# Expert feed-forward loop: PSUM placement of the chunk results, half-slot weight fills with their semaphores, unrolled refill, and expert numbering

A Trainium2 kernel in raw Bass, reviewed for correctness before it was run.

## The reference

~~~python
import jax, jax.numpy as jnp
from jax import lax
import numpy as np
D_MODEL = 1024
BATCH = 1
SEQ = 256
DEPTH = 2
DEC_BATCH = 8
DEC_SEQ = 1
PAST_LEN = 2048
PAGE_SIZE = 128
N_EVEN = (DEPTH + 1) // 2
N_ODD = DEPTH // 2
GLA_HEADS = 4
GLA_DV = D_MODEL // 2 // GLA_HEADS
GLA_DK = GLA_DV // 2
GLA_KW = GLA_HEADS * GLA_DK
GLA_VW = GLA_HEADS * GLA_DV
GLA_GATE_RANK = 16
GLA_TAU = 16.0
GLA_CHUNK = 16
CONV_CH = D_MODEL // 2
CONV_WIDTH = 31
IN0_SIZES = (GLA_KW, GLA_KW, GLA_VW, GLA_VW, GLA_GATE_RANK, 2 * CONV_CH)
IN0_WIDTH = sum(IN0_SIZES)
MIX0_WIDTH = GLA_VW + CONV_CH
POOL_WINDOWS = (2, 4, 8, 16)
POOL_GROUPS = len(POOL_WINDOWS)
POOL_GC = D_MODEL // POOL_GROUPS
POOL_BUF = max(POOL_WINDOWS) - 1
MOE_GROUPS = 4
MOE_EXPERTS = 4
MOE_TOPK = 2
MOE_FF = 512
ALPHA = (2 * DEPTH) ** 0.25
BETA = (8 * DEPTH) ** -0.25
LN_EPS = 1e-5
kernel_name = "hybrid_gla_conformer_pool_hmoe_step"
def _standardize(x):
    xf = x.astype(jnp.float32)
    mu = jnp.mean(xf, -1, keepdims=True)
    var = jnp.mean(jnp.square(xf - mu), -1, keepdims=True)
    return ((xf - mu) * lax.rsqrt(var + LN_EPS)).astype(x.dtype)
def layer_norm(x, gain, bias):
    return _standardize(x) * gain + bias
def ada_mod(c, w, b):
    m = jax.nn.silu(c) @ w + b
    shift, scale, gate = jnp.split(m, 3, axis=-1)
    return shift[:, None], scale[:, None], gate[:, None]
def gla_recurrence(q, k, v, log_a, s0):
    B, L = q.shape[:2]
    C = min(GLA_CHUNK, L)
    pad = (-L) % C
    f32 = jnp.float32
    q, k, v, log_a = (t.astype(f32) for t in (q, k, v, log_a))
    if pad:
        pw = ((0, 0), (0, pad), (0, 0), (0, 0))
        q, k, v, log_a = (jnp.pad(t, pw) for t in (q, k, v, log_a))
    n = (L + pad) // C
    def to_chunks(t):
        return t.reshape(B, n, C, GLA_HEADS, t.shape[-1]).transpose(1, 0, 3, 2, 4)
    mask = jnp.tril(jnp.ones((C, C), dtype=bool))[:, :, None]
    def step(s, inp):
        qc, kc, vc, ac = inp
        b = jnp.cumsum(ac, axis=2)
        o_inter = jnp.einsum('bhck,bhkv->bhcv', qc * jnp.exp(b), s)
        diff = b[:, :, :, None, :] - b[:, :, None, :, :]
        dec = jnp.where(mask, jnp.exp(jnp.where(mask, diff, 0.0)), 0.0)
        att = jnp.einsum('bhtk,bhsk,bhtsk->bhts', qc, kc, dec)
        o_intra = jnp.einsum('bhts,bhsv->bhtv', att, vc)
        b_last = b[:, :, -1]
        s_new = jnp.exp(b_last)[..., None] * s + jnp.einsum(
            'bhsk,bhsv->bhkv', kc * jnp.exp(b_last[:, :, None] - b), vc)
        return s_new, o_inter + o_intra
    s_fin, o = lax.scan(step, s0.astype(f32),
                        (to_chunks(q), to_chunks(k), to_chunks(v), to_chunks(log_a)))
    o = o.transpose(1, 0, 3, 2, 4).reshape(B, n * C, GLA_HEADS, GLA_DV)[:, :L]
    return o, s_fin.astype(s0.dtype)
def mixer_even(h, s_gla, conv_buf, w_in, w_a2, b_a, gla_norm_g, conv_w, conv_b,
               conv_ln_g, conv_ln_b, w_out):
    B, L, _ = h.shape
    z = h @ w_in
    q, k, v, g, a_lr, u = jnp.split(z, np.cumsum(IN0_SIZES)[:-1].tolist(), axis=-1)
    q = q.reshape(B, L, GLA_HEADS, GLA_DK) * (GLA_DK ** -0.5)
    k = k.reshape(B, L, GLA_HEADS, GLA_DK)
    v = v.reshape(B, L, GLA_HEADS, GLA_DV)
    log_a = jax.nn.log_sigmoid((a_lr @ w_a2 + b_a).astype(jnp.float32)) / GLA_TAU
    log_a = log_a.reshape(B, L, GLA_HEADS, GLA_DK)
    o, s_new = gla_recurrence(q, k, v, log_a, s_gla)
    o = _standardize(o.astype(h.dtype)).reshape(B, L, GLA_VW) * gla_norm_g
    o = o * jax.nn.silu(g)
    ua, ug = jnp.split(u, 2, axis=-1)
    glu = ua * jax.nn.sigmoid(ug)
    full = jnp.concatenate([conv_buf.astype(glu.dtype), glu], axis=1)
    y = lax.conv_general_dilated(full, conv_w[:, None, :].astype(full.dtype), window_strides=(1,),
                                 padding='VALID', dimension_numbers=('NWC', 'WIO', 'NWC'),
                                 feature_group_count=CONV_CH) + conv_b
    y = jax.nn.silu(layer_norm(y, conv_ln_g, conv_ln_b))
    new_buf = full[:, -(CONV_WIDTH - 1):]
    return jnp.concatenate([o, y], axis=-1) @ w_out, s_new, new_buf
def mixer_odd(h, pool_buf, start_pos, w_grp, pool_scale, w_out):
    B, L, D = h.shape
    full = jnp.concatenate([pool_buf.astype(h.dtype), h], axis=1)
    cs = jnp.cumsum(full.astype(jnp.float32), axis=1)
    cs = jnp.concatenate([jnp.zeros((B, 1, D), jnp.float32), cs], axis=1)
    end = cs[:, POOL_BUF + 1:]
    pos = start_pos + jnp.arange(L)
    outs = []
    for gi, w in enumerate(POOL_WINDOWS):
        sl = slice(gi * POOL_GC, (gi + 1) * POOL_GC)
        start = cs[:, POOL_BUF + 1 - w: POOL_BUF + 1 - w + L, sl]
        cnt = jnp.minimum(w, pos + 1).astype(jnp.float32)[None, :, None]
        outs.append((end[..., sl] - start) / cnt)
    pooled = jnp.concatenate(outs, axis=-1).astype(h.dtype) - h
    mixed = jnp.einsum('blgc,gcd->blgd', pooled.reshape(B, L, POOL_GROUPS, POOL_GC), w_grp)
    mixed = mixed.reshape(B, L, D) * pool_scale
    return mixed @ w_out, full[:, -POOL_BUF:]
def hier_moe(h, w_coarse, b_coarse, w_fine, b_fine, w_gate, w_up, w_down):
    B, L, D = h.shape
    t = h.reshape(-1, D)
    pc = jax.nn.softmax((t @ w_coarse + b_coarse).astype(jnp.float32), axis=-1)
    pg, gidx = lax.top_k(pc, 1)
    fine_logits = jnp.einsum('td,gde->tge', t, w_fine) + b_fine
    fine_sel = jnp.take_along_axis(fine_logits, gidx[:, :, None], axis=1)[:, 0]
    pf = jax.nn.softmax(fine_sel.astype(jnp.float32), axis=-1)
    vals, eidx = lax.top_k(pf, MOE_TOPK)
    wts = pg * (vals / jnp.sum(vals, -1, keepdims=True))
    fine_w = jnp.sum(jax.nn.one_hot(eidx, MOE_EXPERTS) * wts[..., None], axis=1)
    comb = (jax.nn.one_hot(gidx[:, 0], MOE_GROUPS)[:, :, None] * fine_w[:, None, :]).astype(t.dtype)
    out = jnp.zeros_like(t)
    for g in range(MOE_GROUPS):
        hid = jax.nn.silu(jnp.einsum('td,edf->tef', t, w_gate[g])) * jnp.einsum('td,edf->tef', t, w_up[g])
        out = out + jnp.einsum('tef,efd->td', hid * comb[:, g, :, None], w_down[g])
    return out.reshape(B, L, D)
def trunk(x, c, s_gla, s_conv, s_pool, start_pos, p):
    new_gla, new_conv, new_pool = [], [], []
    for layer in range(DEPTH):
        i = layer // 2
        shift, scale, gate = ada_mod(c, p['w_ada'][layer, 0], p['b_ada'][layer, 0])
        h = x * (1 + scale) + shift
        if layer % 2 == 0:
            m, sg, sc = mixer_even(h, s_gla[i], s_conv[i], p['w_in_even'][i], p['w_a2'][i], p['b_a'][i],
                                   p['gla_norm_g'][i], p['conv_w'][i], p['conv_b'][i], p['conv_ln_g'][i],
                                   p['conv_ln_b'][i], p['w_out_even'][i])
            new_gla.append(sg)
            new_conv.append(sc)
        else:
            m, sp = mixer_odd(h, s_pool[i], start_pos, p['w_grp_pool'][i], p['pool_scale'][i],
                              p['w_out_odd'][i])
            new_pool.append(sp)
        x = layer_norm(ALPHA * x + (1 + gate) * m, p['ln_g'][layer, 0], p['ln_b'][layer, 0])
        shift, scale, gate = ada_mod(c, p['w_ada'][layer, 1], p['b_ada'][layer, 1])
        h = x * (1 + scale) + shift
        m = hier_moe(h, p['w_coarse'][layer], p['b_coarse'][layer], p['w_fine'][layer], p['b_fine'][layer],
                     p['w_gate'][layer], p['w_up'][layer], p['w_down'][layer])
        x = layer_norm(ALPHA * x + (1 + gate) * m, p['ln_g'][layer, 1], p['ln_b'][layer, 1])
    return x, jnp.stack(new_gla), jnp.stack(new_conv), jnp.stack(new_pool)
def setup_inputs(seed: int = 0) -> dict:
    key = jax.random.key(seed)
    ks = iter(jax.random.split(key, 40))
    nrm = lambda shape, s: jax.random.normal(next(ks), shape, jnp.float32) * s
    D = D_MODEL
    return {
        "x_prompt": nrm((BATCH, SEQ, D), 1.0),
        "x_sample": nrm((DEC_BATCH, DEC_SEQ, D), 1.0),
        "state_gla": nrm((N_EVEN, DEC_BATCH, GLA_HEADS, GLA_DK, GLA_DV), 1.0),
        "state_conv": nrm((N_EVEN, DEC_BATCH, CONV_WIDTH - 1, CONV_CH), 0.5),
        "state_pool": nrm((N_ODD, DEC_BATCH, POOL_BUF, D), 1.0),
        "c_prompt": nrm((BATCH, D), 1.0),
        "c_sample": nrm((DEC_BATCH, D), 1.0),
        "w_ada": nrm((DEPTH, 2, D, 3 * D), 0.2 * D ** -0.5),
        "b_ada": nrm((DEPTH, 2, 3 * D), 0.02),
        "ln_g": 1.0 + nrm((DEPTH, 2, D), 0.02),
        "ln_b": nrm((DEPTH, 2, D), 0.02),
        "w_in_even": nrm((N_EVEN, D, IN0_WIDTH), D ** -0.5),
        "w_a2": nrm((N_EVEN, GLA_GATE_RANK, GLA_KW), GLA_GATE_RANK ** -0.5),
        "b_a": nrm((N_EVEN, GLA_KW), 0.1),
        "gla_norm_g": 1.0 + nrm((N_EVEN, GLA_VW), 0.02),
        "conv_w": nrm((N_EVEN, CONV_WIDTH, CONV_CH), CONV_WIDTH ** -0.5),
        "conv_b": nrm((N_EVEN, CONV_CH), 0.02),
        "conv_ln_g": 1.0 + nrm((N_EVEN, CONV_CH), 0.02),
        "conv_ln_b": nrm((N_EVEN, CONV_CH), 0.02),
        "w_out_even": nrm((N_EVEN, MIX0_WIDTH, D), BETA * MIX0_WIDTH ** -0.5),
        "w_grp_pool": nrm((N_ODD, POOL_GROUPS, POOL_GC, POOL_GC), POOL_GC ** -0.5),
        "pool_scale": 1.0 + nrm((N_ODD, D), 0.1),
        "w_out_odd": nrm((N_ODD, D, D), BETA * D ** -0.5),
        "w_coarse": nrm((DEPTH, D, MOE_GROUPS), D ** -0.5),
        "b_coarse": nrm((DEPTH, MOE_GROUPS), 0.01),
        "w_fine": nrm((DEPTH, MOE_GROUPS, D, MOE_EXPERTS), D ** -0.5),
        "b_fine": nrm((DEPTH, MOE_GROUPS, MOE_EXPERTS), 0.01),
        "w_gate": nrm((DEPTH, MOE_GROUPS, MOE_EXPERTS, D, MOE_FF), D ** -0.5),
        "w_up": nrm((DEPTH, MOE_GROUPS, MOE_EXPERTS, D, MOE_FF), D ** -0.5),
        "w_down": nrm((DEPTH, MOE_GROUPS, MOE_EXPERTS, MOE_FF, D), BETA * MOE_FF ** -0.5),
    }
def reference(x_prompt, x_sample, state_gla, state_conv, state_pool, c_prompt, c_sample,
              w_ada, b_ada, ln_g, ln_b, w_in_even, w_a2, b_a, gla_norm_g, conv_w, conv_b,
              conv_ln_g, conv_ln_b, w_out_even, w_grp_pool, pool_scale, w_out_odd,
              w_coarse, b_coarse, w_fine, b_fine, w_gate, w_up, w_down):
    p = dict(w_ada=w_ada, b_ada=b_ada, ln_g=ln_g, ln_b=ln_b, w_in_even=w_in_even, w_a2=w_a2, b_a=b_a,
             gla_norm_g=gla_norm_g, conv_w=conv_w, conv_b=conv_b, conv_ln_g=conv_ln_g,
             conv_ln_b=conv_ln_b, w_out_even=w_out_even, w_grp_pool=w_grp_pool, pool_scale=pool_scale,
             w_out_odd=w_out_odd, w_coarse=w_coarse, b_coarse=b_coarse, w_fine=w_fine, b_fine=b_fine,
             w_gate=w_gate, w_up=w_up, w_down=w_down)
    z_gla = jnp.zeros((N_EVEN, BATCH) + state_gla.shape[2:], state_gla.dtype)
    z_conv = jnp.zeros((N_EVEN, BATCH) + state_conv.shape[2:], state_conv.dtype)
    z_pool = jnp.zeros((N_ODD, BATCH) + state_pool.shape[2:], state_pool.dtype)
    y_prompt, g_p, cv_p, pl_p = trunk(x_prompt, c_prompt, z_gla, z_conv, z_pool, 0, p)
    y_sample, g_s, cv_s, pl_s = trunk(x_sample, c_sample, state_gla, state_conv, state_pool, PAST_LEN, p)
    return (y_prompt, y_sample, g_p, cv_p, pl_p, g_s, cv_s, pl_s)
_drawn_inputs = setup_inputs
def setup_inputs(seed=0):
    import zlib
    import numpy as np
    out = dict(_drawn_inputs(seed))
    spreads = {}
    factors = {'gla_norm_g': 91.664,
     'conv_b': 7.001,
     'conv_ln_g': 82.606,
     'conv_ln_b': 84.382,
     'b_coarse': 8.0,
     'b_fine': 24.025}
    for name, (base, spread) in spreads.items():
        noise = np.random.default_rng([zlib.crc32(name.encode()), seed]).standard_normal(out[name].shape)
        drawn = base * np.exp(spread * noise) if base else spread * noise
        out[name] = __import__('jax').numpy.asarray(drawn.astype(out[name].dtype))
    for name, factor in factors.items():
        out[name] = (out[name] * factor).astype(out[name].dtype)
    return out
~~~

## The kernel before

This version passed the check below.

Parts that the change does not touch are left out, as marked.

~~~python
from contextlib import ExitStack
import numpy as np
import concourse.bass as bass
from concourse import mybir
F32 = mybir.dt.float32
I32 = mybir.dt.int32
BF16 = mybir.dt.bfloat16
ALU = mybir.AluOpType
ACT = mybir.ActivationFunctionType
AX_X = mybir.AxisListType.X
P = 128
D = 1024
KD = D // P
SEQ = 256
NS = 8
T = SEQ + NS
TT = 3
HEADS, DK, DV = 4, 64, 128
TAPS = 31
HIST = TAPS - 1
CC = 4
PBUF = 15
WINDOWS = (2, 4, 8, 16)
EXPERTS = 16
FF = 512
KF = FF // P
C = 32
MAXCH = EXPERTS + (2 * T) // C + 1
STEPS = (T + C - 1) // C
ALPHA = (2 * 2) ** 0.25
EPS = 1e-5
TAU = 16.0
LEVELS = 7
RAMP = 16
NONE = 8192.0
FAR = 1e30
ADA_UNITS, ADA_FRONT = 6, 4
PIECES = [(0, 0, 4), (0, 4, 6), (1, 0, 4), (1, 4, 6), (2, 0, 3), (2, 3, 4), (2, 4, 6), (3, 0, 4), (3, 4, 6)]
V_LNG, V_LNB, V_BA, V_GN, V_CB, V_CLG, V_CLB, V_PS, V_CW = 96, 128, 160, 162, 166, 170, 174, 178, 186
V_ALL = V_CW + TAPS * CC
K_ID, K_ONE, K_TRI = 0, 128, 256
K_MASK = 384
K_TOKENS = K_MASK + LEVELS * 128
K_SLOT = K_TOKENS + SEQ + 4 * NS
K_BASE = K_SLOT + C
K_NCH = K_BASE + MAXCH + 2
K_TOK = K_NCH + STEPS
K_RCNT = K_TOK + TT
K_SELB = K_RCNT + 4 * RAMP
K_SELP = K_SELB + NS * DK
K_SELC = K_SELP + 4 * NS
K_VALID = K_SELC + 2 * NS
K_DESC = K_VALID + TT
K_HEAD = K_DESC + 4
K_NONE = K_HEAD + 7
K_ALL = K_NONE + TT
NSLOT = 9
RING = 6
LATE0 = 3200
SETS = [[(4, 5, 0), (6, 7, 8), (1, 2, 3)], [(6, 7, 8), (0, 1, 2), (3, 4, 5)]]
# ... lines 61 to 73 left out
PLAN = load_plan()
SLOT = dict(PLAN)
SET_FILLS = [[1, 1], [2 + EXPERTS // 3, 1 + EXPERTS // 3]]
FILL = {n: [s for m, s in PLAN[:i + 1] if len(m) == 2].count(SLOT[n]) for i, (n, _) in enumerate(PLAN)}
ORDER = [n for n, _ in PLAN]
# ... lines 79 to 116 left out
class Steps:
    def __init__(self, eng, sem):
        self.eng, self.sem, self.value, self.done = eng, sem, {}, []
    def __call__(self, ins, signal=None):
        s = self.sem if signal is None else signal
        ins.then_inc(s, 1)
# ... lines 123 to 128 left out
def build(nc, I, O):
    with ExitStack() as ctx:
        def sb(name, shape, dt=F32):
            return ctx.enter_context(nc.sbuf_tensor(name, shape, dt))
        def sem(name):
            return ctx.enter_context(nc.semaphore(name))
# ... lines 135 to 155 left out
        used = [0]
        def part(cols, restart=None):
            if restart is not None:
                used[0] = restart
# ... lines 160 to 188 left out
        TAPPED = len(tapped)
        SHARED = [(c, j) for c in (1, 3) for j in range(TAPS)] + [(2, j) for j in range(TAPS - 4, TAPS)]
        NSHARED = len(SHARED)
# ... lines 192 to 197 left out
        PW = 16 + SEQ
# ... lines 199 to 213 left out
        NCH = MAXCH + 1
# ... lines 215 to 222 left out
        pick2 = part(2 * TT * EXPERTS).rearrange("p (i t n) -> p i t n", i=2, t=TT)
        pick = [pick2[:, i] for i in range(2)]
        nch = part(EXPERTS)
        incl = part(EXPERTS)
# ... lines 227 to 239 left out
        outb = htm
        tab = [sb(f"chunk_table{l}", [P, EXPERTS + 1], I32) for l in range(2)]
        bounds = [sb(f"expert_bounds{l}", [P, 6], I32) for l in range(2)]
        onef = sb("onef", [P, EXPERTS])
        epsb = sb("epsb", [P, 1])
        rowsA = t2f[:, 0:3 * P].rearrange("p (a n) -> p a n", a=3)
        ident = con[:, K_ID:K_ID + P]
        ones = con[:, K_ONE:K_ONE + P]
        tri = con[:, K_TRI:K_TRI + P]
        tokens = con[:, K_TOKENS:K_TOKENS + SEQ + 4 * NS]
        banks = ctx.enter_context(nc.psum_tensor("bank", [P, 8, 512], F32))
        bank = [banks[:, i, :] for i in range(8)]
        ASIDE = (12, 13, 14, 22, 23)
        def ada_bank(i):
            if i in ASIDE:
                return bank[7][:, 2 * P:]
            return bank[7 if i < 2 * ADA_UNITS else 3]
        def ada_rows_bank(i):
            return bank[6 if i <= 2 * ADA_UNITS or i == 22 else 2]
        fold = cT[:, 9 * KD:9 * KD + 18].rearrange("p (h w) -> p h w", h=2)
        GFIN, ROUTE = bank[0][:, 0:2 * DV], bank[6][:, 256:512]
        RANKS = bank[0][:, 0:64]
        POOLED = bank[6][:, 0:KD * NS]
        LN_SUM, LN_VAR = [bank[i][:, 0:T] for i in (4, 0, 0, 0)], [bank[i][:, 0:T] for i in (5, 1, 1, 1)]
        GU, TABS = bank[0][:, 0:2 * P], bank[0][:, 3 * P:4 * P]
        GATH, Y = bank[1][:, 0:2 * P], bank[7][:, 0:2 * P]
        SUM = [bank[2 + i // 2][:, SEQ * (i % 2):SEQ * (i % 2 + 1)] for i in range(KD)]
        SAMPLES, SAMPLES_T = bank[6][:, 0:DK], bank[6][:, P:2 * P]
        MEAN_PART, VAR_PART = ([bank[i][:, 0:T] for i in n] for n in ((5, 0, 1, 0), (0, 4, 4, 4)))
        LOGITS, LOGITS_S = [bank[i][0:20, 0:SEQ] for i in (0, 4)], [bank[i][0:20, 0:NS] for i in (1, 5)]
        ACT_TILES = 6
        GROUPS = (3, 0, 1, 2)
        GROUP_TILES = [2 * g + c for g in GROUPS for c in range(2)]
        s_con, s_rows, s_x, s_c, s_small, s_state, s_hist = map(sem, (
            "constants_in", "vectors_in", "x_in", "c_in", "small_in", "state_in", "history_in"))
        s_mix1 = sem("mixer1_small_in")
        s_con2 = sem("masks_in")
        s_conv = sem("conv_small_in")
        s_final = sem("final_rows_in_out")
        final_rows = ring[:, 0, 0:2 * D].rearrange("p (i n) -> p i n", i=2)
        FINAL_AFFINE = {n: I[n].rearrange("l s d -> (l s) d")[3:4, :] for n in ("ln_g", "ln_b")}
        XT = [banks[:, 0:2, :], banks[:, 2:4, :], banks[0:NS, 6:8, :]]
        moments = stat[:, 64:100].rearrange("p (t h n) -> p t h n", t=TT, h=2)
        mean_var = stat[:, 104:104 + 2 * TT].rearrange("p (t n) -> p t n", n=2)
        final_rstd, final_shift = stat[:, 112:112 + TT], stat[:, 116:116 + TT]
        final_z = t1f[:, 0:2 * D].rearrange("p (t n) -> p t n", t=2)
        final_s = af[0:NS, 0:D]
        unit_in = [sem(f"slot_filled{i}") for i in range(NSLOT)]
        gu_in, down_in = ([sem(f"{n}_in{j}") for j in range(3)] for n in ("gate_up", "down"))
        s_out = sem("stored")
        act_n, dve_n, pool_n = sem("act_steps"), sem("dve_steps"), sem("pool_steps")
        ev = {}
        def E(name):
            if name not in ev:
                ev[name] = sem(name)
            return ev[name]
        def unit_free(eng, name):
            for n in last_held(name):
                if n[0] == "ada":
                    eng.wait_ge(E("ada_units"), n[1] + 1)
                elif n[0] == "in":
                    eng.wait_ge(E("z_done"), Z_TILES.index((n[1], 3)) + 1)
                else:
                    eng.wait_ge(E(n[0] + "_done"), 4 * (n[1] + 1))
        def unit_ready(pe, name):
            pe.wait_ge(unit_in[SLOT[name]], 16 * FILL[name])
        def held(s):
            return ring[:, s, :] if s < RING else late[:, s - RING, :]
        def slot(name, m):
            return held(SLOT[name]).rearrange("p (k n) -> p k n", k=m)
        def bcast(ap, shape):
            return ap.broadcast_to(shape)
        w_in = I["w_in_even"][0]
        zcols = {"q": 0, "k": 256, "v": 512, "g": 1024, "alr": 1536, "ua": 1552, "ug": 2064}
        def ksplit(ap):
            return ap.rearrange("(k p) n -> p k n", p=P)
        def ada_slice(i):
            s, n = divmod(i, ADA_UNITS)
            return ksplit(I["w_ada"][s // 2, s % 2][:, FF * n:FF * (n + 1)])
        def unit_source(name):
            kind, n = name
            if kind == "ada":
                return ada_slice(n)
            if kind == "in":
                a = zcols["q" if n == "qk" else n]
                return ksplit(w_in[:, a:a + FF])
            return ksplit(I["w_out_even" if kind == "out0" else "w_out_odd"][0][:, FF * n:FF * (n + 1)])
        ONCE = {n: sem(n) for n in ("table_ready", "bounds_ready", "hots_ready", "tabs_done", "tabs_copied", "zeroed",
                                 "samples_copied", "samples_turned")}
        M = [{**ONCE, **{n: sem(f"{n}{l}") for n in (
            "pick_half", "picked", "gathered", "chunk_ready", "gu_done", "silu_done", "hid_done", "hid_turned", "down_done", "y_copied", "scat_ready", "scattered")}} for l in range(2)]
        LN_BASE = [0, KD, 2 * KD + 1, 3 * KD + 1]
        VEC_ROWS = []
        for col, t, r0, name in ((0, 0, 0, "b_ada"), (V_LNG, 1, 0, "ln_g"), (V_LNB, 1, 32, "ln_b"),
                                 (V_BA, 1, 64, "b_a"), (V_GN, 1, 66, "gla_norm_g"), (V_CB, 1, 70, "conv_b"),
                                 (V_CLG, 1, 74, "conv_ln_g"), (V_CLB, 1, 78, "conv_ln_b"),
                                 (V_PS, 1, 82, "pool_scale"), (V_CW, 2, 0, "conv_w")):
            a = I[name]
            lead = " ".join("abc"[:len(a.shape) - 1])
            VEC_ROWS.append((col, r0, t, a.rearrange(f"{lead} (n p) -> ({lead} n) p", p=P)))
        N_ROWS, N_SMALL, N_ROUTE, N_HIST = len(VEC_ROWS), 2, 14, 2
        def ln_gain(idx, k):
            return vec[:, V_LNG + KD * idx + k:V_LNG + KD * idx + k + 1]
        def ln_bias(idx, k):
            return vec[:, V_LNB + KD * idx + k:V_LNB + KD * idx + k + 1]
        Z_UNITS = ("qk", "ug", "ua", "v", "g")
        Z_TILES = ([("alr", 0), ("qk", 0), ("la", 0), ("la", 1)] + [("qk", n) for n in range(1, 4)]
                   + [(nm, n) for n in range(4) for nm in ("ug", "ua")] + [(nm, n) for nm in ("v", "g") for n in range(4)])
        Z_BANK = [0, 1, 2, 3, 4, 5, 0] + [4 + i % 2 for i in range(16)]
        Z_BY = ["d" if nm in ("la", "ua") else "a" for nm, _ in Z_TILES]
        Z_COUNT = {w: Z_BY.count(w) for w in "ad"}
        def h_ready(eng, idx, k):
            if k < ACT_TILES:
                eng.wait_ge(E("ln_h"), ACT_TILES * idx + k + 1)
            else:
                eng.wait_ge(E("ln_h_last"), (KD - ACT_TILES) * idx + k - ACT_TILES + 1)
        def z_free(eng, i):
            eng.wait_ge(E("z_copied_" + Z_BY[i]), Z_BY[:i + 1].count(Z_BY[i]))
        def tap(j, c):
            return vec[:, V_CW + j * CC + c:V_CW + j * CC + c + 1]
        ATTENTION = ("v_tr0", "v_tr1", "vs_tr", "hist_done", "o_done", "kl_tr", "conv_rows_tr", "gfin_done", "os_done")
        def attended(name):
            return E("attention_step"), ATTENTION.index(name) + 1
        block = ctx.enter_context(nc.Block())
        @block.sync
        def _(sp):
            sp.dma_start(cs[0:1, 0, :], I["c_prompt"]).then_inc(s_c, 16)
            sp.dma_start(cs[1:9, 0, :], I["c_sample"]).then_inc(s_c, 16)
            sp.dma_start(con[:, 0:K_MASK], I["shape_constants"][:, 0:K_MASK]).then_inc(s_con, 16)
            def fill(name):
                sp.dma_start(slot(name, KD), unit_source(name)).then_inc(unit_in[SLOT[name]], 16)
            def expert_unit(l, i, e1):
                name = ("w_gate", "w_up", "w_down")[i]
                w = I[name][l].rearrange("g e d f -> (g e) d f")[e1]
                if not isinstance(e1, int):
                    w = w.rearrange("a d f -> (a d) f")
                return w.rearrange("(k p) n -> p k n" if i == 2 else "(p k) n -> p k n", p=P)
            def fill_expert(l, e, i, e1=None):
                name = (l, e, i)
                sp.dma_start(slot(name, KD if i < 2 else KF), expert_unit(l, i, e if e1 is None else e1))\
                    .then_inc((gu_in if i < 2 else down_in)[e % 3], 16)
            def fill_rest(l):
                sp.wait_ge(M[l]["table_ready"], l + 1)
                with sp.Fori(1, EXPERTS // 3) as ep:
                    for j in range(3):
                        e = sp.snap(3 * ep + j)
                        chunks = sp.value_load(tab[l][0:1, bass.ds(e - 2, 1)], min_val=1, max_val=MAXCH)
                        for i in range(3):
                            sp.wait_ge(M[l]["gu_done" if i < 2 else "down_done"], chunks)
                            fill_expert(l, j, i, bass.ds(e, 1))
                chunks = sp.value_load(tab[l][0:1, EXPERTS - 3:EXPERTS - 2], min_val=1, max_val=MAXCH)
                for i in range(3):
                    sp.wait_ge(M[l]["gu_done" if i < 2 else "down_done"], chunks)
                    fill_expert(l, EXPERTS - 1, i)
            for name in ORDER[:ORDER.index(("ada", 12)) + 1]:
                if name == ("in", "ug"):
                    sp.dma_start(con[:, K_MASK:], I["shape_constants"][:, K_MASK:]).then_inc(s_con2, 16)
                unit_free(sp, name)
                fill(name)
            sp.wait_ge(E("mix0_stored"), 1)
            sp.wait_ge(E("out0_src"), HEADS)
            sp.wait_ge(E("cn_silu"), CC)
            fill_expert(0, 1, 0)
            for i in (13, 10, 14, 11):
                unit_free(sp, ("ada", i))
                fill(("ada", i))
            sp.wait_ge(E("out0_done"), KD)
            fill_expert(0, 1, 1)
            for i in range(2):
                unit_free(sp, (0, 0, i))
                fill_expert(0, 0, i)
            sp.wait_ge(E("tm_tr"), 2 * TT)
            fill_expert(0, 1, 2)
            unit_free(sp, (0, 0, 2))
            fill_expert(0, 0, 2)
            for i in range(3):
                unit_free(sp, (0, 2, i))
                fill_expert(0, 2, i)
            fill_rest(0)
            chunks14 = sp.value_load(tab[0][0:1, EXPERTS - 1:EXPERTS], min_val=1, max_val=MAXCH)
            for i in range(3):
                sp.wait_ge(M[0]["gu_done" if i < 2 else "down_done"], chunks14)
                fill(("ada", 15 + i))
            chunks15 = sp.value_load(tab[0][0:1, EXPERTS:EXPERTS + 1], min_val=1, max_val=MAXCH)
            sp.wait_ge(M[0]["gu_done"], chunks15)
            for i in range(2):
                fill(("out1", i))
            sp.wait_ge(M[0]["down_done"], chunks15)
            fill(("ada", 18))
            for i in range(19, 22):
# ... lines 430 to 432 left out
            for i in range(2):
                fill_expert(1, 0, i)
            unit_free(sp, ("ada", 22))
            fill(("ada", 22))
            for i in range(2):
                unit_free(sp, (1, 1, i))
                fill_expert(1, 1, i)
            unit_free(sp, ("ada", 23))
            fill(("ada", 23))
            unit_free(sp, (1, 1, 2))
            fill_expert(1, 1, 2)
            unit_free(sp, (1, 2, 0))
            fill_expert(1, 2, 0)
            sp.wait_ge(E("tm_tr"), 4 * TT)
            fill_expert(1, 0, 2)
            for i in range(1, 3):
                unit_free(sp, (1, 2, i))
                fill_expert(1, 2, i)
            fill_rest(1)
            chunks13 = sp.value_load(tab[1][0:1, EXPERTS - 2:EXPERTS - 1], min_val=1, max_val=MAXCH)
            sp.wait_ge(M[1]["gu_done"], chunks13)
            for i, n in enumerate(("ln_g", "ln_b")):
                sp.dma_start(final_rows[:, i, :], FINAL_AFFINE[n].broadcast_to([P, D])).then_inc(s_final, 16)
# ... lines 456 to 463 left out
        def _(pe):
            mm, tr = nc.tensor.matmul, nc.tensor.transpose
            pending = []
            def ada_unit(i, columns=True):
# ... lines 468 to 471 left out
                unit_ready(pe, ("ada", i))
                w = slot(("ada", i), KD)
                for k in range(KD):
                    for hf in range(2):
# ... lines 476 to 505 left out
            def spread_sum(n, dst, name):
                pe.wait_ge(E("ln_part_copied"), n)
                mm(dst, ones, ln_part[:, :], start=True, stop=True).then_inc(E(name), 1)
            def layer_norm_sum(idx, half):
                pe.wait_ge(E("ln_r"), LN_BASE[idx] + 4 * half + 4)
                last = partial_sums(MEAN_PART[idx], t1, range(4 * half, 4 * half + 4), not half)
                if half:
                    last.then_inc(E("ln_part_done"), 1)
            def layer_norm_sum_x(idx):
                for half in range(2):
                    pe.wait_ge(E("ln_r"), LN_BASE[idx] + 4 * half + 5)
                    last = partial_sums(MEAN_PART[idx], x, range(4 * half, 4 * half + 4), not half)
                last.then_inc(E("ln_part_done"), 1)
            def layer_norm_mean(idx):
                spread_sum(2 * idx + 1, LN_SUM[idx], "ln_sum")
            def layer_norm_var(idx):
                for half in range(2):
                    pe.wait_ge(E("ln_sq"), 4 * idx + 2 * half + 2)
                    last = partial_sums(VAR_PART[idx], t2, range(4 * half, 4 * half + 4), not half)
                last.then_inc(E("ln_part_done"), 1)
# ... lines 526 to 574 left out
            def moe(l):
                m = M[l]
                def gather(n):
                    pe.wait_ge(m["picked"], n)
                    for t in range(TT):
                        for q in range(4):
                            last = mm(GATH[C * q:C * (q + 1), :].rearrange("p (k i) -> p k i", k=KD), pk[:, t, :],
                                      htm[:, t, :].rearrange("p (k q i) -> p q k i", k=KD, q=4)[:, q],
                                      start=(t == 0), stop=(t == TT - 1), tile_position=(0, C * q))
                    last.then_inc(m["gathered"], 1)
                def tables():
                    pe.wait_ge(m["hots_ready"], l + 1)
# ... lines 587 to 592 left out
                    last.then_inc(m["tabs_done"], 1)
                def gate_up(wgu, ks):
                    for k in ks:
                        for q in range(4):
                            cols = wgu[:, :, FF * k:FF * (k + 1)].rearrange("p a (j q i) -> p q a j i", j=KF, q=4)[:, q]
                            last = mm(GU[C * q:C * (q + 1), :].rearrange("p (a j i) -> p a j i", a=2, j=KF),
                                      hgc[:, C * k:C * (k + 1)], cols, start=(k == 0), stop=(k == KD - 1),
                                      tile_position=(0, C * q))
                    return last
                def down(wd):
                    for q in range(4):
                        for dq in range(4):
                            last = mm(Y[C * dq:C * (dq + 1), :], hidt[:, C * q:C * (q + 1)],
                                      wd[:, q, 2 * P * dq:2 * P * (dq + 1)], start=(q == 0), stop=(q == 3),
                                      tile_position=(0, C * dq))
                    last.then_inc(m["down_done"], 1)
                def clear_sums(*which):
                    nothing, finite = ysb.bitcast(BF16), con[:, 0:2 * P].bitcast(BF16)
# ... lines 611 to 613 left out
                def rows_ready(n):
                    pe.wait_ge(m["scat_ready"], n)
                    pe.wait_ge(m["y_copied"], n)
                def sample_sums(final=False):
                    for q in range(4):
# ... lines 619 to 621 left out
                def scatter(final=False):
                    for b in range(2):
                        for dq in range(4):
                            r = slice(C * dq, C * (dq + 1))
                            last = mm(SUM[2 * dq + b], ysb[r, P * b:P * (b + 1)], sct[r, 0:SEQ], start=False, stop=final and b == 1,
                                      tile_position=(C * dq, 0))
                    return last
                pe.wait_ge(E("tm_a"), 2 * TT * (l + 1))
                pe.wait_ge(m["zeroed"], l + 1)
                clear_sums(2, 4, 5)
                gather(1)
                tables()
                pe.wait_ge(E("ada_copied"), (5, 9)[l])
                clear_sums(6, 3)
                pe.wait_ge(m["tabs_copied"], l + 1)
                for n in ("y_copied", "scat_ready"):
                    pe.sem_inc(m[n], 1)
                pe.wait_ge(m["table_ready"], l + 1)
                pe.wait_ge(m["bounds_ready"], l + 1)
                def expert(j, lo, hi, both_filled, filled):
                    s = SETS[l][j]
                    wgu, wd = (ring, late)[s[0] >= RING][:, s[0] % RING:s[0] % RING + 2], slot((l, j, 2), KF)
                    with pe.Fori(lo, hi) as g:
                        g1, g2 = pe.snap(g + 1), pe.snap(g + 2)
                        pe.wait_ge(m["chunk_ready"], g1)
                        pe.wait_ge(gu_in[j], both_filled)
                        gate_up(wgu, range(KD)).then_inc(m["gu_done"], 1)
                        rows_ready(g1)
                        gather(g2)
                        scatter()
                        sample_sums().then_inc(m["scattered"], 1)
                        pe.wait_ge(m["hid_turned"], g1)
                        pe.wait_ge(down_in[j], filled)
                        down(wd)
                def bounds_of(group, n):
                    word = pe.value_load(bounds[l][0:1, group], min_val=0, max_val=2 ** 24 - 1)
                    return [pe.snap(((word >> (6 * i)) & 63).with_bounds(min_val=0, max_val=MAXCH)) for i in range(n + 1)]
                with pe.Fori(0, EXPERTS // 3) as ep:
                    both_filled, filled = ([pe.snap(n * (ep + SET_FILLS[l][j])) for j in range(2)] for n in (32, 16))
                    b = bounds_of(bass.ds(ep, 1), 3)
                    for j in range(3):
                        expert(j, b[j], b[j + 1], both_filled[min(j, 1)], filled[min(j, 1)])
                lo, hi = bounds_of(slice(5, 6), 1)
                expert(0, lo, hi, *[n * (SET_FILLS[l][0] + EXPERTS // 3) for n in (32, 16)])
                total = pe.value_load(tab[l][0:1, EXPERTS:EXPERTS + 1], min_val=EXPERTS, max_val=MAXCH)
                g1 = pe.snap(total + 1)
                rows_ready(g1)
                sample_sums(True)
                scatter(True).then_inc(m["scattered"], 1)
                pe.wait_ge(m["chunk_ready"], g1)
                pe.wait_ge(m["samples_copied"], l + 1)
                tr(SAMPLES_T, smp, ident).then_inc(m["samples_turned"], 1)
# ... lines 674 to 695 left out
            def z_tile(i):
# ... lines 697 to 708 left out
                else:
                    if n == 0:
                        unit_ready(pe, ("in", name))
                    w = slot(("in", name), KD)
                    for k in range(KD):
                        last = mm(o[:, 0:T], w[:, k, P * n:P * (n + 1)], h[:, k, :],
                                  start=(k == 0), stop=(k == KD - 1))
                last.then_inc(E("z_done"), 1)
            def level(s):
                pe.wait_ge(E("level_qk"), s + 1)
                if s >= 2:
                    pe.wait_ge(E("level_copied"), s - 1)
                qs, ks = (q_, k_) if s == 0 else (qt[:, :, SEQ * (s % 2):SEQ * (s % 2 + 1)],
                                                 kt[:, :, SEQ * (s % 2):SEQ * (s % 2 + 1)])
                n = 2 if s <= LEVELS else 1
                for hd in range(HEADS):
                    o, r = bank[2 * (s % 2) + hd % 2], slice(DK * (hd % 2), DK * (hd % 2 + 1))
                    for tt in range(n):
                        tq = tt if s <= LEVELS else 1
                        c0 = P * (n * (hd // 2) + tt)
                        last = mm(o[:, c0:c0 + P], ks[r, hd // 2, P * tt:P * (tt + 1)],
                                  qs[r, hd // 2, P * tq:P * (tq + 1)], start=True, stop=True)
                last.then_inc(E("level_done"), 1)
# ... lines 732 to 811 left out
            pe.wait_ge(E("tap_added"), NSHARED)
            partial_sums(bank[3][:, 0:T], t1[:, CC:], range(CC), None).then_inc(E("norm_sums"), 1)
            pe.wait_ge(E("cn_part_copied"), 1)
            mm(bank[3][:, 0:T], ones, ln_part[:, :], start=True, stop=True).then_inc(E("norm_sums"), 1)
            pe.wait_ge(E("norm_sq"), 1)
            partial_sums(bank[0][:, 0:T], t2, range(HEADS), None).then_inc(E("norm_sums"), 1)
            pe.wait_ge(E("norm_sq"), 3)
            partial_sums(bank[4][:, 0:T], t2[:, CC:], range(CC), None).then_inc(E("norm_sums"), 1)
            ada_columns()
            pe.wait_ge(E("cn_part_copied"), 2)
# ... lines 822 to 919 left out
        def _(act):
            fn = nc.scalar.activation
            A = Steps(act, act_n)
            def copy(dst, src, signal=None, scale=1.0):
                return A(fn(dst, src, ACT.Copy, scale=scale), signal)
            def ada_unit(i):
# ... lines 926 to 1091 left out
            def moe(l):
# ... lines 1093 to 1095 left out
                with act.Fori(0, total) as g:
                    g1 = act.snap(g + 1)
                    act.wait_ge(m["gu_done"], g1)
                    fn(silu, GU[:, 0:P], ACT.Silu).then_inc(m["silu_done"], 1)
                    act.wait_ge(m["down_done"], g1)
                    act.wait_ge(m["scattered"], g1)
                    fn(ysb, Y, ACT.Copy).then_inc(m["y_copied"], 1)
            def route(l, units):
                routing_logits(l)
# ... lines 1105 to 1140 left out
        def _(dve):
            v = nc.vector
            S = Steps(dve, dve_n)
            def tt(out, a, b, op, signal=None):
                return S(v.tensor_tensor(out, a, b, op), signal)
            def ts(out, a, s1, s2, op0, op1, signal=None):
                return S(v.tensor_scalar(out, a, s1, s2, op0, op1), signal)
            def stt(out, a, s, b, op0, op1, signal=None):
                return S(v.scalar_tensor_tensor(out=out, in0=a, scalar=s, in1=b, op0=op0, op1=op1), signal)
            def one_op(out, a, s1, op, signal=None):
                return S(v.tensor_scalar(out, a, s1, None, op), signal)
            S(v.memset(htm[:, 2, :], 0.0), E("htm_zeroed"))
# ... lines 1153 to 1400 left out
            def final_norm():
# ... lines 1402 to 1407 left out
                for t in range(TT):
                    n = min(P, T - t * P)
                    S(v.bn_aggr(mean_var[0:n, t, :], moments[0:n, t, :, :]), E("final_moments") if t == TT - 1 else None)
                S.sync()
                gain, bias = (final_rows[:, i, :] for i in range(2))
# ... lines 1413 to 1423 left out
                for hf in range(2):
                    c = slice(512 * hf, 512 * (hf + 1))
                    stt(outb[:, 1, c], final_z[:, 1, c], final_rstd[:, 1:2], bias[:, c], ALU.mult, ALU.add, E("final_done"))
                dve.wait_ge(E("final_std"), 2)
# ... lines 1428 to 1437 left out
            def routing(l):
                wide = lambda ap: ap.broadcast_to([P, TT, 4])
                d1, e1, eq, grp, fs, d2, e2, b1, f2, b2, num = small[0:11]
                mx, sm, top, m1, m2, den, r1, r2 = one
                dve.wait_ge(E("logits_zeroed"), l + 1)
# ... lines 1443 to 1455 left out
                pr = prod.rearrange("p t (g e) -> p t g e", g=4)
                wide_grp = grp.unsqueeze(3).broadcast_to([P, TT, 4, 4])
                tt(pr, fine, wide_grp, ALU.mult)
                S.sync()
                S(v.tensor_reduce(fs, pr.rearrange("p t g e -> p t e g"), AX_X, ALU.add))
                S.sync()
                S(v.tensor_reduce(m1, fs, AX_X, ALU.max))
                S.sync()
                tt(d2, fs, wide(m1), ALU.subtract, E("route_d"))
                S.sync()
                one_op(eq, d2, 0.0, ALU.is_ge)
                first_of(b1, eq, top)
                S.sync()
                stt(f2, b1, -FAR, d2, ALU.mult, ALU.add)
                S.sync()
                S(v.tensor_reduce(m2, f2, AX_X, ALU.max))
                S.sync()
                tt(eq, f2, wide(m2), ALU.is_equal)
                first_of(b2, eq, top)
                S.sync()
                for i, b in enumerate((b1, b2)):
                    tt(pick[i].rearrange("p t (g e) -> p t g e", g=4), wide_grp,
                       b.unsqueeze(2).broadcast_to([P, TT, 4, 4]), ALU.mult)
                S.sync()
                tt(mask, pick[0], pick[1], ALU.add)
                S.sync()
                tt(mask, mask, con[:, K_VALID:K_VALID + TT].unsqueeze(2).broadcast_to([P, TT, EXPERTS]), ALU.mult,
                   E("route_mask"))
                if l == 0:
                    ada_copy(1, 4)
                dve.wait_ge(E("route_e"), 2 * l + 2)
                S(v.tensor_reduce(sm, e1, AX_X, ALU.add))
                tt(num, b1, b2, ALU.add)
                S.sync()
                tt(num, num, e2, ALU.mult)
                dve.wait_ge(E("route_ranks"), l + 1)
                ranks, count = RANKS[:, 0:TT * EXPERTS].rearrange("p (t n) -> p t n", t=TT), RANKS[:, TT * EXPERTS:]
                wide4 = lambda ap, n: ap.unsqueeze(1).unsqueeze(1).broadcast_to([P, 2, TT, n])
                tt(over, count.unsqueeze(2).broadcast_to([P, EXPERTS, STEPS]),
                   con[:, K_NCH:K_NCH + STEPS].unsqueeze(1).broadcast_to([P, EXPERTS, STEPS]), ALU.is_gt)
                S.sync()
                S(v.tensor_reduce(nch, over, AX_X, ALU.add))
                S.sync()
# ... lines 1499 to 1537 left out
                S.sync()
                S(v.tensor_copy(tab[l][:, :], tabf[:, 0:EXPERTS + 1]), M[l]["table_ready"])
                tt(hot_c[:, :, :, 0, :], hot_b,
                   con[:, K_TOK:K_TOK + TT].unsqueeze(1).unsqueeze(3).broadcast_to([P, 2, TT, NCH]), ALU.mult)
# ... lines 1542 to 1551 left out
            def moe(l):
                m = M[l]
                s = 2 * l + 1
                gate = ada[:, s, 2 * KD:, :]
                dve.wait_ge(m["gathered"], 1)
                S(v.transpose(hgc, GATH), m["chunk_ready"])
                dve.wait_ge(m["tabs_done"], l + 1)
                S(v.tensor_copy(tabs, TABS[:, 0:2 * NCH]), m["tabs_copied"])
                dve.wait_ge(m["tabs_copied"], l + 1)
                total = dve.value_load(tab[l][0:1, EXPERTS:EXPERTS + 1], min_val=EXPERTS, max_val=MAXCH)
                with dve.Fori(0, total) as g:
                    g1, g2 = dve.snap(g + 1), dve.snap(g + 2)
                    dve.wait_ge(m["silu_done"], g1)
                    v.scalar_tensor_tensor(out=hid, in0=silu, scalar=tabs[:, bass.ds(NCH + g, 1)], in1=GU[:, P:2 * P],
                                           op0=ALU.mult, op1=ALU.mult).then_inc(m["hid_done"], 1)
                    dve.wait_ge(m["hid_done"], g1)
                    v.transpose(hidt, hid).then_inc(m["hid_turned"], 1)
                    dve.wait_ge(m["gathered"], g2)
                    v.transpose(hgc, GATH).then_inc(m["chunk_ready"], 1)
                    dve.wait_ge(m["scattered"], g1)
                    v.tensor_scalar(sct, tokens, tabs[:, bass.ds(g, 1)], None, ALU.is_equal)\
                        .then_inc(m["scat_ready"], 1)
                dve.wait_ge(m["scattered"], dve.snap(total + 1))
                raw = stat[:, 0:NS * KD].rearrange("p (k b) -> p k b", k=KD)
                S(v.tensor_copy(smp.rearrange("p (i n) -> p i n", i=2), SAMPLES.unsqueeze(1).broadcast_to([P, 2, DK])),
# ... lines 1577 to 1622 left out
        def _(pool):
            v = nc.gpsimd
            B = Steps(pool, pool_n)
# ... lines 1626 to 1682 left out
            def moe(l):
# ... lines 1684 to 1687 left out
                def picks(g, g1):
                    v.tensor_tensor(flat, all_r, all_b[:, :, bass.ds(g, 1)].broadcast_to([P, 2 * TT, C]), ALU.mult)\
                        .then_inc(m["pick_half"], 1)
                    pool.wait_ge(m["pick_half"], g1)
                    v.tensor_tensor(pk, both[:, 0], both[:, 1], ALU.add).then_inc(m["picked"], 1)
                pool.wait_ge(E("picks_ready"), l + 1)
                picks(0, 1)
                pool.wait_ge(m["table_ready"], l + 1)
                total = pool.value_load(tab[l][0:1, EXPERTS:EXPERTS + 1], min_val=EXPERTS, max_val=MAXCH)
                with pool.Fori(1, pool.snap(total + 1)) as g:
                    pool.wait_ge(m["gathered"], pool.snap(g))
                    picks(g, pool.snap(g + 1))
            moe(0)
# ... lines 1701 to 1711 left out
_INS = ["x_prompt", "x_sample", "state_gla", "state_conv", "state_pool", "c_prompt", "c_sample", "w_ada", "b_ada",
# ... lines 1713 to 1715 left out
_OUTS = [(1, SEQ, D), (NS, 1, D), (1, 1, HEADS, DK, DV), (1, 1, HIST, FF), (1, 1, PBUF, D),
         (1, NS, HEADS, DK, DV), (1, NS, HIST, FF), (1, NS, PBUF, D)]
def kernel(**inputs):
# ... lines 1719 to 1725 left out
    for name, a in arrays.items():
        ins[name[3:]] = nc.dram_tensor(name, a.shape, mybir.dt.from_np(a.dtype), kind="ExternalInput").ap()
    outs = [nc.dram_tensor(f"out_{i}", s, F32, kind="ExternalOutput").ap() for i, s in enumerate(_OUTS)]
# ... lines 1729 to 1732 left out
~~~

## The change

The change lets the weight stream run closer behind the TensorEngine. Each gate/up slot is filled and released in two halves of four k-blocks, with `gu_half` and `gu_in2` beside the existing semaphores, so a refill can start once half of `gate_up` is done. The refill loop is unrolled in Python, and experts are renumbered `e * 4 + g`, so that consecutive experts come from different groups. The down projection's result `Y` moves into the unused upper half of the gather bank, which leaves bank 7 to the modulation units.

~~~diff
--- before.py
+++ after.py
@@ -261,9 +261,9 @@
         RANKS = bank[0][:, 0:64]
         POOLED = bank[6][:, 0:KD * NS]
         LN_SUM, LN_VAR = [bank[i][:, 0:T] for i in (4, 0, 0, 0)], [bank[i][:, 0:T] for i in (5, 1, 1, 1)]
         GU, TABS = bank[0][:, 0:2 * P], bank[0][:, 3 * P:4 * P]
-        GATH, Y = bank[1][:, 0:2 * P], bank[7][:, 0:2 * P]
+        GATH, Y = bank[1][:, 0:2 * P], bank[1][:, 2 * P:4 * P]
         SUM = [bank[2 + i // 2][:, SEQ * (i % 2):SEQ * (i % 2 + 1)] for i in range(KD)]
         SAMPLES, SAMPLES_T = bank[6][:, 0:DK], bank[6][:, P:2 * P]
         MEAN_PART, VAR_PART = ([bank[i][:, 0:T] for i in n] for n in ((5, 0, 1, 0), (0, 4, 4, 4)))
         LOGITS, LOGITS_S = [bank[i][0:20, 0:SEQ] for i in (0, 4)], [bank[i][0:20, 0:NS] for i in (1, 5)]
@@ -284,9 +284,9 @@
         final_rstd, final_shift = stat[:, 112:112 + TT], stat[:, 116:116 + TT]
         final_z = t1f[:, 0:2 * D].rearrange("p (t n) -> p t n", t=2)
         final_s = af[0:NS, 0:D]
         unit_in = [sem(f"slot_filled{i}") for i in range(NSLOT)]
-        gu_in, down_in = ([sem(f"{n}_in{j}") for j in range(3)] for n in ("gate_up", "down"))
+        gu_in, gu_in2, down_in = ([sem(f"{n}_in{j}") for j in range(3)] for n in ("gate_up", "gate_up_rest", "down"))
         s_out = sem("stored")
         act_n, dve_n, pool_n = sem("act_steps"), sem("dve_steps"), sem("pool_steps")
         ev = {}
         def E(name):
@@ -326,9 +326,9 @@
             return ksplit(I["w_out_even" if kind == "out0" else "w_out_odd"][0][:, FF * n:FF * (n + 1)])
         ONCE = {n: sem(n) for n in ("table_ready", "bounds_ready", "hots_ready", "tabs_done", "tabs_copied", "zeroed",
                                  "samples_copied", "samples_turned")}
         M = [{**ONCE, **{n: sem(f"{n}{l}") for n in (
-            "pick_half", "picked", "gathered", "chunk_ready", "gu_done", "silu_done", "hid_done", "hid_turned", "down_done", "y_copied", "scat_ready", "scattered")}} for l in range(2)]
+            "pick_half", "picked", "gathered", "chunk_ready", "gu_half", "gu_done", "silu_done", "hid_done", "hid_turned", "down_done", "y_copied", "scat_ready", "scattered")}} for l in range(2)]
         LN_BASE = [0, KD, 2 * KD + 1, 3 * KD + 1]
         VEC_ROWS = []
         for col, t, r0, name in ((0, 0, 0, "b_ada"), (V_LNG, 1, 0, "ln_g"), (V_LNB, 1, 32, "ln_b"),
                                  (V_BA, 1, 64, "b_a"), (V_GN, 1, 66, "gla_norm_g"), (V_CB, 1, 70, "conv_b"),
@@ -367,31 +367,32 @@
             sp.dma_start(cs[1:9, 0, :], I["c_sample"]).then_inc(s_c, 16)
             sp.dma_start(con[:, 0:K_MASK], I["shape_constants"][:, 0:K_MASK]).then_inc(s_con, 16)
             def fill(name):
                 sp.dma_start(slot(name, KD), unit_source(name)).then_inc(unit_in[SLOT[name]], 16)
-            def expert_unit(l, i, e1):
+            def expert_unit(l, i, e):
                 name = ("w_gate", "w_up", "w_down")[i]
-                w = I[name][l].rearrange("g e d f -> (g e) d f")[e1]
-                if not isinstance(e1, int):
-                    w = w.rearrange("a d f -> (a d) f")
+                w = I[name][l, e % 4, e // 4]
                 return w.rearrange("(k p) n -> p k n" if i == 2 else "(p k) n -> p k n", p=P)
-            def fill_expert(l, e, i, e1=None):
-                name = (l, e, i)
-                sp.dma_start(slot(name, KD if i < 2 else KF), expert_unit(l, i, e if e1 is None else e1))\
-                    .then_inc((gu_in if i < 2 else down_in)[e % 3], 16)
+            def fill_expert(l, e, i):
+                if i < 2:
+                    for half in range(2):
+                        fill_half(l, e, i, half)
+                else:
+                    sp.dma_start(slot((l, e, i), KF), expert_unit(l, i, e)).then_inc(down_in[e % 3], 16)
+            def fill_half(l, e, i, half):
+                ks = slice(KD // 2 * half, KD // 2 * (half + 1))
+                sp.dma_start(slot((l, e, i), KD)[:, ks, :], expert_unit(l, i, e)[:, ks, :])\
+                    .then_inc((gu_in, gu_in2)[half][e % 3], 16)
             def fill_rest(l):
                 sp.wait_ge(M[l]["table_ready"], l + 1)
-                with sp.Fori(1, EXPERTS // 3) as ep:
-                    for j in range(3):
-                        e = sp.snap(3 * ep + j)
-                        chunks = sp.value_load(tab[l][0:1, bass.ds(e - 2, 1)], min_val=1, max_val=MAXCH)
-                        for i in range(3):
-                            sp.wait_ge(M[l]["gu_done" if i < 2 else "down_done"], chunks)
-                            fill_expert(l, j, i, bass.ds(e, 1))
-                chunks = sp.value_load(tab[l][0:1, EXPERTS - 3:EXPERTS - 2], min_val=1, max_val=MAXCH)
-                for i in range(3):
-                    sp.wait_ge(M[l]["gu_done" if i < 2 else "down_done"], chunks)
-                    fill_expert(l, EXPERTS - 1, i)
+                for e in range(3, EXPERTS):
+                    chunks = sp.value_load(tab[l][0:1, e - 2:e - 1], min_val=1, max_val=MAXCH)
+                    for half in range(2):
+                        sp.wait_ge(M[l][("gu_half", "gu_done")[half]], chunks)
+                        for i in range(2):
+                            fill_half(l, e, i, half)
+                    sp.wait_ge(M[l]["down_done"], chunks)
+                    fill_expert(l, e, 2)
             for name in ORDER[:ORDER.index(("ada", 12)) + 1]:
                 if name == ("in", "ug"):
                     sp.dma_start(con[:, K_MASK:], I["shape_constants"][:, K_MASK:]).then_inc(s_con2, 16)
                 unit_free(sp, name)
@@ -644,9 +645,11 @@
                     with pe.Fori(lo, hi) as g:
                         g1, g2 = pe.snap(g + 1), pe.snap(g + 2)
                         pe.wait_ge(m["chunk_ready"], g1)
                         pe.wait_ge(gu_in[j], both_filled)
-                        gate_up(wgu, range(KD)).then_inc(m["gu_done"], 1)
+                        gate_up(wgu, range(KD // 2)).then_inc(m["gu_half"], 1)
+                        pe.wait_ge(gu_in2[j], both_filled)
+                        gate_up(wgu, range(KD // 2, KD)).then_inc(m["gu_done"], 1)
                         rows_ready(g1)
                         gather(g2)
                         scatter()
                         sample_sums().then_inc(m["scattered"], 1)
@@ -1473,9 +1476,9 @@
                 tt(eq, f2, wide(m2), ALU.is_equal)
                 first_of(b2, eq, top)
                 S.sync()
                 for i, b in enumerate((b1, b2)):
-                    tt(pick[i].rearrange("p t (g e) -> p t g e", g=4), wide_grp,
+                    tt(pick[i].rearrange("p t (e g) -> p t g e", g=4), wide_grp,
                        b.unsqueeze(2).broadcast_to([P, TT, 4, 4]), ALU.mult)
                 S.sync()
                 tt(mask, pick[0], pick[1], ALU.add)
                 S.sync()
~~~

## The check

The check is the build for the chip, then a run in the instruction-level simulator with its race detector on. The run must end, and the outputs must be finite and agree with the reference within bounds. The ways it can end:

A. it passes
B. a data race: two accesses to the same memory (SBUF, PSUM or DRAM) that nothing orders, a PSUM bank conflict among them
C. a semaphore race: a wait that different increments can meet, or an increment or clear that is not ordered with a wait and can change what the wait sees
D. deadlock or hang: instructions wait on each other for ever, whether the build finds the cycle, the simulator stops, or the run times out
E. NaN or inf turns up in an output or on the way
F. wrong values: finite, but they differ from the reference by more than the check allows
G. a read of memory that was never written or still holds another tile's data, or an access out of bounds
H. the build refuses the kernel: no space, an operand or instruction that the hardware rules do not allow, or a check of the builder such as low-precision accumulation
I. the chip stops the program with an error

## The review, before the run

**PSUM bank 1 (least trusted).** `GATH` is `bank[1][:, 0:2 * P]` and `Y` is now `bank[1][:, 2 * P:4 * P]`. The columns are disjoint, but the bank and all four quadrants are the same. The Trainium skill's PSUM page says that two engines on one bank and quadrant at once collide even at disjoint columns, so the order must hold per bank.

PE in trip g runs in this order:
- It waits `chunk_ready >= g1` and runs `gate_up`.
- `rows_ready(g1)`, then `gather(g2)` writes bank 1 and raises `gathered` to g2.
- `scatter()`, then `sample_sums()`.
- It waits `hid_turned >= g1` and `down_in`, then `down(wd)` writes bank 1.

DVE in the same trip runs in this order:
- `v.transpose(hidt, hid)` raises `hid_turned` to g1.
- It waits `gathered >= g2`.
- `v.transpose(hgc, GATH)` reads bank 1 and raises `chunk_ready` to g2.

With g = 0, PE may start `down` once `hid_turned` is 1. The DVE read of `GATH` comes after that same increment and is announced only by `chunk_ready = 2`. PE does not wait for 2 until the top of trip 1, after `down`. Nothing therefore orders PE's 16 `down` matmuls against DVE's 256-column read.

The overlap is also likely in time. `gathered` is normally up by then, so `hid_turned` releases both together when the weights are in. This repeats on every trip, 16 to 33 per layer. Before the change `Y` sat in bank 7, and the same schedule was legal.

A second pair is open in bank 1. ACT's `fn(ysb, Y, ACT.Copy)` waits `down_done` and `scattered`. Neither implies that the DVE transpose of `GATH` has ended.

ACT against the next `gather` is closed by `rows_ready`, which waits `y_copied` first. The accumulate bits are safe, because `gather` and `down` each finish their group before the other's `start`.

The old code kept order per bank elsewhere. `pe.wait_ge(m["tabs_copied"], l + 1)` holds `gate_up` off bank 0 although `TABS` and `GU` share no columns.

**Other users of bank 1.** `LN_VAR[1:]` covers columns 0:264 and touches `Y` in eight columns. The final `rows_ready` orders the last `Y` copy before later PE work.

**Half fills.** Each expert adds 2 × 16 to `gu_in[j]` and 2 × 16 to `gu_in2[j]`, and both waits use `both_filled = 32 * (ep + SET_FILLS)`. Layer 0 fills set 0 six times and sets 1 and 2 five times, which matches the layer 1 starts of 7 and 6. The counts are right.

**Slot reuse.** Half 0 is overwritten after `gu_half >= chunks` and half 1 after `gu_done >= chunks`. PE completes matmuls in order, so the reads are over, and PE had already waited for the earlier fills. `tab[e - 2]` for e = 3..15 reads entries 1..13, as before.

**Layout.** `(p k) n -> p k n` sliced by `ks` lands in k-blocks 0..3 or 4..7, and `gate_up` takes the same split. `start=(k == 0)` and `stop=(k == KD - 1)` still bracket one group.

**Expert order.** Weights use `[l, e % 4, e // 4]`, and `pick` is written through `(e g)`, so column n means group n % 4 on both sides. `mask` and the later tables follow `pick`. The visible routing code takes logits in their own `(g e)` view.

**Deadlock.** In the refill loop SP waits only on progress PE can make with weights already resident. No new cycle appears.

**Build.** Five semaphores are added, along with more unrolled `value_load` calls. `SLOT` must name every expert, and `load_plan` is not shown. These are small risks.

**Numerics.** There is no new arithmetic or dtype, and nothing is newly read before it is written.

Chances: A 7%, B 82%, C 2%, D 2%, E 1%, F 2%, G 1%, H 2%, I 1%.

Forecast: B.

## The result

The version failed with a data race.

~~~text
PsumBankConflict: PSUM bank conflict (core 0): PE WRITE(bank) and the earlier DVE READ(bank) both use PSUM bank 1, partitions 0-31, and nothing orders them: the earlier instruction is DVE instruction #301 and engine PE is only synchronized with DVE instructions through #300. Two engines may not access one 2048-byte PSUM bank within the same 32-partition quadrant at the same time, reads included and whether or not their bytes overlap (here partitions 0-127 on DVE and 0-31 on PE): the bank is one single-ported RAM per partition and the hardware does not arbitrate. On trn2 the NEFF runs to completion and NRT reports TRAINIUM_NC_ERROR_TYPE_PSUM_COLLISION (NRT_EXEC_COMPLETED_WITH_ERR, code 1004), a colliding read can return corrupted data and a colliding Activation or DVE write is mostly dropped; measured for every pairing of a PE write, an Activation read or write and a DVE read or write in one block, clean across quadrants and across banks. Order the two with a semaphore wait, or put them on different banks. (neuron-cc's scheduler fences such pairs, in a pass concourse does not run; Tile serializes the accesses to each PSUM bank.)
Prior Instruction I-4219 : DVE StreamTranspose wait:S[gathered0]>=R[DVE_tmp_4216] out=[dt.float32@big_set+1056:[[15616, 128], [1, 256]]] in=[dt.float32@bank_set+512:[[4096, 128], [1, 256]]]  update:S[chunk_ready0]++1
Current Instruction I-1747 :  PE Matmult wait:S[down_in0]>=R[PE_tmp_1744] out=[dt.float32@bank_set+768:[[4096, 32], [1, 256]]] in=[dt.float32@ring_set:[[24576, 128], [1, 256]], dt.float32@big_set+256:[[15616, 128], [1, 32]]] start_tensor_calc=True stop_tensor_calc=False tile_size=(128, 32) tile_position=(0, 0) 
~~~

## The repair

A later version passed the same check. Against the failing version:

~~~diff
--- before.py
+++ after.py
@@ -256,19 +256,19 @@
             return bank[7 if i < 2 * ADA_UNITS else 3]
         def ada_rows_bank(i):
             return bank[6 if i <= 2 * ADA_UNITS or i == 22 else 2]
         fold = cT[:, 9 * KD:9 * KD + 18].rearrange("p (h w) -> p h w", h=2)
         GFIN, ROUTE = bank[0][:, 0:2 * DV], bank[6][:, 256:512]
         RANKS = bank[0][:, 0:64]
         POOLED = bank[6][:, 0:KD * NS]
         LN_SUM, LN_VAR = [bank[i][:, 0:T] for i in (4, 0, 0, 0)], [bank[i][:, 0:T] for i in (5, 1, 1, 1)]
         GU, TABS = bank[0][:, 0:2 * P], bank[0][:, 3 * P:4 * P]
-        GATH, Y = bank[1][:, 0:2 * P], bank[1][:, 2 * P:4 * P]
+        GATH, Y = bank[1][:, 0:2 * P], bank[7][:, 0:2 * P]
         SUM = [bank[2 + i // 2][:, SEQ * (i % 2):SEQ * (i % 2 + 1)] for i in range(KD)]
         SAMPLES, SAMPLES_T = bank[6][:, 0:DK], bank[6][:, P:2 * P]
         MEAN_PART, VAR_PART = ([bank[i][:, 0:T] for i in n] for n in ((5, 0, 1, 0), (0, 4, 4, 4)))
         LOGITS, LOGITS_S = [bank[i][0:20, 0:SEQ] for i in (0, 4)], [bank[i][0:20, 0:NS] for i in (1, 5)]
         ACT_TILES = 6
         GROUPS = (3, 0, 1, 2)
         GROUP_TILES = [2 * g + c for g in GROUPS for c in range(2)]
         s_con, s_rows, s_x, s_c, s_small, s_state, s_hist = map(sem, (
             "constants_in", "vectors_in", "x_in", "c_in", "small_in", "state_in", "history_in"))
~~~

## Why

**The lines at fault.** The change moved the down projection's result: `GATH, Y = bank[1][:, 0:2 * P], bank[1][:, 2 * P:4 * P]`. `GATH` and `Y` have disjoint columns but now share bank 1 and its partitions. The loops were ordered for a `Y` in bank 7, and the change added no wait for the new sharing.

**Reading the message.** One row of `banks` is 8 × 512 = 4096 elements.
- `bank_set+512` is bank 1, column 0. That is `GATH`, read by the `v.transpose(hgc, GATH)` inside the DVE loop: its wait on `gathered0` uses a register, and it updates `chunk_ready0`.
- `bank_set+768` is bank 1, column 256, which is `Y`. The flags `start_tensor_calc=True stop_tensor_calc=False` mean `q == 0`, and `tile_position=(0, 0)` means `dq == 0`. It is therefore the first of the 16 matmuls of `down(wd)`.
- `gathered0` places it in layer 0 and `down_in0` in an expert with `j = 0`.

**Order of events in one trip g.** PE runs `gather(g2)`, `scatter()`, `sample_sums()`, then `pe.wait_ge(m["hid_turned"], g1)`, the wait on `down_in[j]`, and `down(wd)`. DVE runs `v.transpose(hidt, hid).then_inc(m["hid_turned"], 1)`, then `dve.wait_ge(m["gathered"], g2)`, then the transpose of `GATH`.

The last DVE event that PE waits for before `down` is thus the transpose into `hidt`. The read of `GATH` is the next DVE instruction in the code. It is announced by `chunk_ready` reaching g2, and PE waits for that only after `down`: at the top of the next trip or, for the last trip, behind the loops after the final `scatter(True)`. This fits "only synchronized with DVE instructions through #300" against a read numbered #301, although the tool does not print what #300 is.

`gather(g2)` stands before `down` on PE, so `gathered` does not keep the two apart either. Once `hid_turned` rises, DVE may read bank 1 while PE writes it.

**A second open pair.** ACT's `fn(ysb, Y, ACT.Copy)` waits for `down_done` and `scattered`. Neither implies that the DVE read of `GATH` has ended. The tool reported only the PE pair, so this one rests on the code.

**The repair.** One line changes: `Y` goes back to `bank[7][:, 0:2 * P]`. DVE then reads `GATH` in bank 1 while PE writes, and ACT reads, `Y` in bank 7. Both pairs disappear, because the accesses no longer meet in any bank. That is a cure and does not merely silence the check. Reuse of `Y` stays ordered by `down_done` on one side and `rows_ready`, which waits for `y_copied`, on the other.

**Lines with no part in it.** The half fills with `gu_in2` and `gu_half`, the unrolled `fill_rest`, the weight index `[l, e % 4, e // 4]` and the `(e g)` view of `pick` all remain, and the repaired version passed.

**Another cure, not run.** With `Y` kept in bank 1, `pe.wait_ge(m["chunk_ready"], g2)` before `down(wd)` would order the PE pair. It would also order the ACT pair, through `down_done`. No cycle follows, since once `hid_turned` is up DVE needs only `gathered` at g2 for that transpose, and PE has already issued `gather(g2)`. PE would then wait for the second transpose in every trip.

**Not settled.** The message does not name the trip, and whether the two accesses overlap in time on a chip was not run.

## On a chip

Yes, whenever the two accesses overlap in time: the Trainium skill's page on PSUM says the hardware neither arbitrates nor stalls here, that the run ends with status 1004, and that a colliding read mostly returns wrong data even at disjoint columns. The read at risk fills `hgc`, the next chunk's input to `gate_up`. That the two can overlap rests on the code; no chip run is shown.

## The review in hindsight

The review was right in cause and letter. The deciding step was to drop the disjoint columns as an argument and ask what PE has waited for when `down` starts: "The DVE read of `GATH` comes after that same increment and is announced only by `chunk_ready = 2`." The tool reported that pair, PE writing `Y` against the in-loop DVE transpose of `GATH`. Comparing with bank 0, where `tabs_copied` holds `gate_up` back although `TABS` and `GU` share no columns, showed that the existing code kept order by bank.

The passed repair supports the other closures: the fill counts, the slot reuse, the expert order and the build all stood unchanged in a version that passed.

One point can be put more strongly. The review said `gathered` "is normally up by then", which is a matter of timing at the moment `hid_turned` rises; at the later moment when `down` writes, the code settles it. `gather(g2)` precedes `down` in PE's program order and matmuls complete in order, so once `down` writes, `gathered` no longer holds DVE back at all. The second pair, ACT against DVE, was named but never reported, so it stays a reading of the code.

## What to carry to other kernels

When a PSUM tile moves into a bank that already holds another tile, list every engine that touches the bank and find a wait between each pair from different engines, reads included. Disjoint columns are no defence: the Trainium skill's PSUM page puts the rule at bank and 32-partition quadrant. For each pair, take the increments the second engine has waited for and check that the first engine's access has completed before one of them, and does not merely follow them in the same trip.
